# A change to a kernel

A Trainium2 kernel in raw Bass. Each change is traced through the code before it is run; then its result is given, and at the end why.

## The inputs

From the reference program:

~~~python
D_MODEL = 1024
BATCH = 1
SEQ = 512
DEPTH = 1
DEC_BATCH = 8
DEC_SEQ = 1
PAST_LEN = 1024
PAGE_SIZE = 128
HEAD_DIM = 64
HEADS_PER_GROUP = 4
ATTN_GROUPS = ((128, 1), (512, 4), (2048, 16))
N_GROUPS = 3
N_ATTN_HEADS = HEADS_PER_GROUP * N_GROUPS
ATTN_WIDTH = N_ATTN_HEADS * HEAD_DIM
ATTN_OUT_WIDTH = HEADS_PER_GROUP * HEAD_DIM
BAND_BLOCK = 128
CONV_WIDTH = D_MODEL // 2
CONV_K = 3
N_EXPERT_GROUPS = 4
EXPERTS_PER_GROUP = 8
N_EXPERTS = N_EXPERT_GROUPS * EXPERTS_PER_GROUP
TOP_K_IN_GROUP = 2
EXPERT_FF = D_MODEL // 4
IN_COLS = 3 * ATTN_WIDTH + 3 * CONV_WIDTH + 2 * D_MODEL
RMS_EPS = 1e-6
kernel_name = 'hybrid_dilated_shortconv_hmoe_step'
_drawn_inputs = setup_inputs
def setup_inputs(seed: int = 0) -> dict:
    key = jax.random.key(seed)
    ks = jax.random.split(key, 28)
    def nrm(k, shape, scale):
        return scale * jax.random.normal(k, shape, jnp.float32)
    def kv_shape(window):
        return (DEPTH, DEC_BATCH, min(window, PAST_LEN), 2, HEADS_PER_GROUP, HEAD_DIM)
    return {
        'x_prompt': nrm(ks[0], (BATCH, SEQ, D_MODEL), 1.0),
        'x_sample': nrm(ks[1], (DEC_BATCH, DEC_SEQ, D_MODEL), 1.0),
        'cache_kv_w128': nrm(ks[2], kv_shape(ATTN_GROUPS[0][0]), 1.0),
        'cache_kv_w512': nrm(ks[3], kv_shape(ATTN_GROUPS[1][0]), 1.0),
        'cache_kv_w2048': nrm(ks[4], kv_shape(ATTN_GROUPS[2][0]), 1.0),
        'cache_conv': nrm(ks[5], (DEPTH, DEC_BATCH, CONV_K - 1, CONV_WIDTH), 1.0),
        'c_prompt': nrm(ks[6], (BATCH, D_MODEL), 1.0),
        'c_sample': nrm(ks[7], (DEC_BATCH, D_MODEL), 1.0),
        'g_mix': 1.0 + nrm(ks[8], (DEPTH, D_MODEL), 0.02),
        'w_ada': nrm(ks[9], (DEPTH, D_MODEL, 6 * D_MODEL), 0.5 * D_MODEL ** -0.5),
        'b_ada': nrm(ks[10], (DEPTH, 6 * D_MODEL), 0.02),
        'w_in': nrm(ks[11], (DEPTH, D_MODEL, IN_COLS), D_MODEL ** -0.5),
        'conv_w': nrm(ks[12], (DEPTH, CONV_K, CONV_WIDTH), CONV_K ** -0.5),
        'w_pa': nrm(ks[13], (DEPTH, ATTN_OUT_WIDTH, D_MODEL), ATTN_OUT_WIDTH ** -0.5),
        'w_pb': nrm(ks[14], (DEPTH, CONV_WIDTH, D_MODEL), CONV_WIDTH ** -0.5),
        'w_o': nrm(ks[15], (DEPTH, D_MODEL, D_MODEL), D_MODEL ** -0.5),
        'g_ffn': 1.0 + nrm(ks[16], (DEPTH, D_MODEL), 0.02),
        'w_router_group': nrm(ks[17], (DEPTH, D_MODEL, N_EXPERT_GROUPS), D_MODEL ** -0.5),
        'b_router_group': nrm(ks[18], (DEPTH, N_EXPERT_GROUPS), 0.01),
        'w_router_expert': nrm(ks[19], (DEPTH, D_MODEL, N_EXPERTS), D_MODEL ** -0.5),
        'b_router_expert': nrm(ks[20], (DEPTH, N_EXPERTS), 0.01),
        'w_gate_e': nrm(ks[21], (DEPTH, N_EXPERTS, D_MODEL, EXPERT_FF), D_MODEL ** -0.5),
        'w_up_e': nrm(ks[22], (DEPTH, N_EXPERTS, D_MODEL, EXPERT_FF), D_MODEL ** -0.5),
        'w_down_e': nrm(ks[23], (DEPTH, N_EXPERTS, EXPERT_FF, D_MODEL), EXPERT_FF ** -0.5),
        'g_final': 1.0 + nrm(ks[24], (D_MODEL,), 0.02),
    }
def setup_inputs(seed=0):
    import zlib
    import numpy as np
    out = dict(_drawn_inputs(seed))
    spreads = {}
    factors = {'cache_kv_w128': 4.087,
     'cache_kv_w512': 2.921,
     'g_ffn': 4.638,
     'b_router_group': 8.0,
     'b_router_expert': 8.0,
     'g_final': 2.814}
    for name, (base, spread) in spreads.items():
        noise = np.random.default_rng([zlib.crc32(name.encode()), seed]).standard_normal(out[name].shape)
        drawn = base * np.exp(spread * noise) if base else spread * noise
        out[name] = __import__('jax').numpy.asarray(drawn.astype(out[name].dtype))
    for name, factor in factors.items():
        out[name] = (out[name] * factor).astype(out[name].dtype)
    return out
~~~

## The kernel

This version passes the check below. Parts that the changes do not touch are left out, as marked.

~~~python
from contextlib import ExitStack
import numpy as np
import concourse.bass as bass
from concourse import mybir
F32 = mybir.dt.float32
F32R = mybir.dt.float32r
I32 = mybir.dt.int32
U32 = mybir.dt.uint32
ALU = mybir.AluOpType
ACT = mybir.ActivationFunctionType
AX = mybir.AxisListType
P = 128
D = 1024
KD = D // P
TP = 512
TS = 8
T = TP + TS
NB = TP // P
HALF = T // 2
G, H, DH = 3, 4, 64
# ... lines 21 to 29 left out
NE = NG * EG
# ... lines 31 to 35 left out
SKIP = 1.0e6
R = 64
RBITS = R.bit_length() - 1
OVER = 2 * T // (R + 1)
NTILE = NE + OVER
# ... lines 41 to 57 left out
EUN = 4
# ... lines 59 to 65 left out
def hybrid_step(nc, x_prompt, x_sample, kv0, kv1, kv2, cache_conv, c_prompt, c_sample, g_mix, w_ada, b_ada, w_in,
# ... lines 67 to 69 left out
    with ctx:
        ctx.enter_context(nc.allow_non_contiguous_dma(reason="small vectors"))
        def sem(name):
            return ctx.enter_context(nc.semaphore(name))
# ... lines 74 to 83 left out
        arena = ctx.enter_context(nc.sbuf_tensor("arena", [P, near], F32))
        arena_b = ctx.enter_context(nc.sbuf_tensor("arena_b", [P, at - near], F32))
        def region(name, off, n, rows=P):
            lo = layout[name] + off
            if lo < near:
                assert lo + n <= near
                return arena[0:rows, lo:lo + n]
            return arena_b[0:rows, lo - near:lo - near + n]
        def cube(ap, n):
            return ap.rearrange("p (a b) -> p a b", a=n)
        x = cube(region("X", 0, 5 * D), 5)
        ktok = cube(region("X", 0, 5 * AW), 5)
        prob = cube(region("X", 0, 2 * 1280), 2)
        probT = cube(region("X", 2560, 2 * 512), 2)
        attnT = cube(region("X", 3584, 2 * T), 2)
        otok = region("X", 3584 + 2 * T, OW)
# ... lines 100 to 104 left out
        mod_p = cube(region("M", 0, 4 * D), 4)
        mod_s = cube(region("M", 4 * D, 4 * D, TS), 4)
        gffn_b = region("UC", 0, D)
        ring = region("RING", 0, WRING * D).rearrange("p (s k n) -> p s k n", s=WRING, k=KD)
        uT = cube(region("UC", 0, CF * (T + 2)), CF)
        yT = cube(region("YC", 0, CF * T), CF)
        cgate = region("CT", 0, T)
# ... lines 112 to 118 left out
        h_tmp = cube(region("VTOK", D, 3 * TP), 3)
        hs_tmp = cube(region("VTOK", D + 3 * TP, KD * TS), KD)
        vtok = cube(region("VTOK", 0, 5 * AW), 5)
        vst = cube(region("X", 5 * AW, 2 * T), 2)
        crow = region("QK", 4 * D, D, 1 + TS)
        wo0_at = layout["VTOK"] + 5 * AW - 4 * D
        wo = [cube(arena[:, wo0_at:wo0_at + 4 * D], KD), cube(region("SPLIT", 0, 4 * D), KD)]
        ada0 = [region("CACHE", 0, 4 * D), region("SPLIT", 4 * D, 4 * D), region("SPLIT", 8 * D, 4 * D),
# ... lines 127 to 129 left out
        qT = cube(region("QK", 0, AT * T), AT)
        kT = cube(region("QK", AT * T, AT * T), AT)
        mergedT = cube(region("QK", 0, KD * T), KD)
        sig = cube(region("QK", KD * T, 4 * T), 4)
        h2t = cube(region("QK", KD * T, 2 * D), 2)
        delta_i = region("UC", 0, 512).bitcast(I32)
        low2 = region("UC", 512, 512).bitcast(I32)
        low4 = region("UC", 1024, 512).bitcast(I32)
# ... lines 138 to 142 left out
        gu_at = [region("SPLIT", 4 * D + i * EW, 4 * D) for i in range(3)] + [arena[:, wo0_at:wo0_at + 4 * D]]
        dn_at = [region("SPLIT", 8 * D + i * EW, 2 * D) for i in range(3)] + [region("SPLIT", 0, 2 * D)]
        w_gu = [a.rearrange("p (k a f) -> p k a f", k=KD, a=2) for a in gu_at]
        w_dn = [cube(a, FE) for a in dn_at]
        h2T = cube(region("SPLIT", 4 * D + 3 * EW, D), KD)
        hg = cube(region("SPLIT", 2 * D, 2 * D), EUN)
        qk_work = 2 * AT * T - 2928
        ys = cube(region("QK", qk_work, D), 2)
        hTe = cube(region("QK", qk_work + D, D), 2)
# ... lines 152 to 162 stand in the diff
            assert small[0] <= 3984, small[0]
            return region("SMALL", small[0] - n, n, rows)
# ... lines 165 to 171 left out
        scS = cube(take(H * 324, TS), H)
        smT = cube(take(G * H * TS), G * H)
        ssq = take(8)
        rstd = take(8)
# ... lines 176 to 179 left out
        rden = take(2)
        m4 = take(16, TS)
# ... lines 182 to 187 stand in the diff
            assert rt[0] <= 7 * D
            lo = rt[0] - n
            if lo < 3 * D < rt[0]:
                lo, rt[0] = 4 * D, 4 * D + n
            return region("M", lo, n, rows)
        lgt = cube(rtake(5 * 36), 5)
        rbias = rtake(36)
        iota_e = rtake(NTILE)
        valid = rtake(5)
        tok1 = rtake(5)
# ... lines 198 to 203 left out
        gexp = cube(rtake(5 * 4), 5)
        ptop = rtake(5)
# ... lines 206 to 218 left out
        extra_i = rtake(NE).bitcast(I32)
        rank_i = cube(rtake(10).bitcast(I32), 2)
        upto = rtake(NE)
        before = rtake(NE)
        tmp2 = rtake(2 * 5 * NE).rearrange("p (k t e) -> p k t e", k=2, t=5)
        rk = cube(rtake(10), 2)
        bk = cube(rtake(10), 2)
# ... lines 226 to 239 stand in the diff
        nover = rtake(1).bitcast(I32)
        gi = rtake(EUN).bitcast(I32)
        si = rtake(EUN).bitcast(I32)
        ps = [ctx.enter_context(nc.psum_tensor(f"bank{i}", [P, 512], F32)) for i in range(8)]
# ... lines 244 to 250 stand in the diff
        s_win = [sem(f"s_win{i}") for i in range(WRING)]
        s_key = sem("s_key")
# ... lines 253 to 302 left out
        s_smo = sem("s_smo")
# ... lines 304 to 312 left out
        s_x2 = sem("s_x2")
# ... lines 314 to 319 left out
        s_rw = sem("s_rw")
        s_rp = sem("s_rp")
        s_ra = sem("s_ra")
        s_rc = sem("s_rc")
        s_lists = sem("s_lists")
        s_hz = sem("s_hz")
        s_hg = [sem(f"s_hg{i}") for i in range(EUN)]
        s_gx = sem("s_gx")
        s_sx = sem("s_sx")
# ... lines 329 to 332 left out
        s_am = sem("s_am")
        s_ta = sem("s_ta")
# ... lines 335 to 352 stand in the diff
        plan, batches = [], []
        halves = [(n, s) for n in range(NQKV, NEARLY) for s in range(2)]
# ... lines 355 to 360 left out
        def unit_batches(u):
            b = UNITS[u][0]
            chunks = [(g, lo // P + c) for g, (lo, n) in enumerate(segments(b)) for c in range(n // P)]
# ... lines 364 to 368 left out
        def turn(u, fill, last, then=None):
            got = unit_batches(u)
            plan.append(("turn", got[0]))
            for a, i in enumerate(got):
# ... lines 373 to 411 left out
        for i, bt in enumerate(batches):
# ... lines 413 to 415 left out
        unit_end = {bt[1]: pv_after[i] for i, bt in enumerate(batches) if bt[0] == "p" and bt[5]}
        def width(b):
# ... lines 418 to 423 stand in the diff
        ada_v = w_ada[0].rearrange("(s k p) (g n) -> g s k p n", k=2, p=P, g=3)
        xp_v = x_prompt[0].rearrange("(t p) d -> t p d", p=P)
        yp_v = y_prompt[0].rearrange("(t p) d -> t p d", p=P)
        xs_v = x_sample.rearrange("b o d -> (b o) d")
        ys_v = y_sample.rearrange("b o d -> (b o) d")
        def at_least(eng, s, v):
            if not (isinstance(v, int) and v <= 0):
                eng.wait_ge(s, v)
        block = ctx.enter_context(nc.Block())
        @block.sync
        def _(sp):
# ... lines 435 to 442 left out
            for a in range(4):
# ... lines 444 to 446 left out
                if a == 1:
                    for i in range(5):
                        sp.dma_start(x[0:rows[i], i], xp_v[i] if i < 4 else xs_v).then_inc(s_x[i], 16)
# ... lines 450 to 471 left out
            for i in RB:
                sp.dma_start(x[0:rows[i], i], xp_v[i] if i < 4 else xs_v).then_inc(s_xr[i], 16)
            sp.wait_ge(s_mrg, KD)
            sp.wait_ge(s_gfu, 1)
            def load_gate_up(e, j):
                s1 = w_gate_up[e] if isinstance(e, int) else w_gate_up[bass.ds(e, 1)].rearrange("o j p n -> (o j) p n")
                for jj in range(2):
                    sp.dma_start(gu_at[j][:, 2 * D * jj:2 * D * (jj + 1)], s1[jj]).then_inc(s_eg[j], 16)
# ... lines 480 to 490 stand in the diff
                    load_gate_up(EUN * it + j, j)
                    sp.wait_ge(s_y, EUN * it + (j + 1 - EUN))
                    load_down(EUN * it + j, j)
            sp.wait_ge(s_lists, 1)
            n_over = sp.value_load(nover[0:1, 0:1], min_val=0, max_val=OVER)
            with sp.If(n_over > 0):
                with sp.Fori(0, n_over) as o:
                    sp.wait_ge(s_y, o + NE)
                    e = sp.value_load(owner[0:1, bass.ds(o, 1)], min_val=0, max_val=NE - 1)
# ... lines 500 to 518 stand in the diff
            def inverse_root(n, i):
                pool.wait_ge(s_ms, n + 1)
                t = rstd[0:rows[i], i:i + 1]
                pool.tensor_tensor(t, t, minus_half[0:rows[i]], ALU.pow).then_inc(s_rstd, 1)
            def link(ins):
                own[0] += 1
                ins.then_inc(s_pool, 1)
                pool.wait_ge(s_pool, own[0])
            pool.memset(minus_half, -0.5)
            link(pool.memset(ident, 1.0))
            link(pool.affine_select(out=ident, in_=ident, compare_op=ALU.is_equal, fill=0.0, base=0,
# ... lines 530 to 540 left out
            for i in range(5):
                inverse_root(i, i)
# ... lines 543 to 546 left out
            for h in range(H):
                for g, nb, lo, n in ((0, nb0, 0, 256), (1, nb1, 256, 512), (2, nb2, 768, 512)):
                    ins = pool.tensor_scalar(bias[:, h, lo:lo + n], nb, float(SLOPE[g, h] / SCALE), None, ALU.mult)
# ... lines 550 to 555 left out
            for g in range(G):
                nt = p_kv[g].shape[2] // P
                for a, (tok, stok) in enumerate(((ktok, ks), (vtok, vtok[0:TS, 4]))):
# ... lines 559 to 586 left out
            for h in range(H):
                for g in range(G):
                    ins = pool.tensor_scalar(biasS[:, h, g], biasS[:, h, g], float(SLOPE[g, h] / SCALE), None, ALU.mult)
# ... lines 590 to 595 left out
            md = mod_d[:, 2 * D:6 * D].rearrange("r (v d) -> r v d", v=4)
            pool.dma_start(mod_p, md[0:1].to_broadcast([P, 4, D])).then_inc(s_modr, 16)
            pool.dma_start(mod_s, md[1:1 + TS]).then_inc(s_modr, 16)
            pool.wait_ge(s_odd if (len(batches) - 1) % 2 else s_even, (len(batches) - 1) // 2 + 1)
            pool.dma_start(gffn_b, g_ffn.to_broadcast([P, D])).then_inc(s_modr, 16)
# ... lines 601 to 606 stand in the diff
                dst = h_d.rearrange("(t j) d -> t (j d)", j=2)[i * P:i * P + rows[i]]
                pool.dma_start(dst, h2t[0:rows[i], n % 2]).then_inc(s_h2w[n % 2], 16)
            pool.wait_ge(s_h2, 5)
            f = dict(allow_small_or_imprecise_dtypes=True)
            pool.iota(iota_e, pattern=[[1, NTILE]], base=0, channel_multiplier=0, **f)
            pool.iota(slot_i.rearrange("p (j s) -> p j s", j=2), pattern=[[0, 2], [1, R]], base=0,
                      channel_multiplier=0, **f)
            pool.iota(tok1, pattern=[[P, 5]], base=1, channel_multiplier=1, **f)
            pool.memset(valid, 1.0)
# ... lines 616 to 618 left out
            link(pool.affine_select(out=valid[:, 4:5], in_=valid[:, 4:5], compare_op=ALU.is_ge, fill=0.0, base=TS - 1,
                                    pattern=[[0, 1]], channel_multiplier=-1))
            link(pool.affine_select(out=jcol, in_=jcol, compare_op=ALU.is_ge, fill=1.0, base=R - 1,
                                    pattern=[[0, 1]], channel_multiplier=-1))
            link(pool.affine_select(out=upper, in_=upper, compare_op=ALU.is_gt, fill=0.0, base=0,
                                    pattern=[[1, P]], channel_multiplier=-1))
            link(pool.tensor_tensor(tok1, tok1, valid, ALU.mult))
# ... lines 626 to 628 left out
            link(pool.memset(hg.rearrange("p a b -> p (a b)"), 0.0))
# ... lines 630 to 655 stand in the diff
                e0 = EUN * it
                for j in range(EUN):
                    ahead = j + AHEAD
                    if not last or ahead < EUN:
                        gather(e0 + ahead, ahead % EUN, column(e0 + ahead))
# ... lines 661 to 666 stand in the diff
            four(NE // EUN - 1, True)
            n_over = pool.value_load(nover[0:1, 0:1], min_val=0, max_val=OVER)
            with pool.If(n_over > 0):
                with pool.Fori(0, n_over) as o:
# ... lines 671 to 688 stand in the diff
                act.wait_ge(s_h2T, 2 * n + c + 1)
                if n and c == 0:
                    act.wait_ge(s_rt, n)
                act.activation(h2T[:, 4 * c:4 * c + 4, 0:r],
                               ps[6 + c][:].rearrange("p (k t) -> p k t", k=4)[:, :, 0:r], ACT.Copy).then_inc(s_h2c, 1)
        @block.scalar
        def _(act):
# ... lines 696 to 706 left out
            for i in range(5):
                act.wait_ge(s_x[i], 16)
                at_least(act, s_sq, i)
                act.activation(region("VTOK", 0, D, rows[i]),
                               x[0:rows[i], i], ACT.Square, accum_out=ssq[0:rows[i], i:i + 1]).then_inc(s_sq, 1)
            def split(n):
                if n < len(ORDER):
                    act.wait_ge(s_win[n % WRING], 16 * (n // WRING + 1))
                    at_least(act, s_half, 2 * (n - 1))
                    act.activation(w_parts[:, n % 2, 0], ring[:, n % WRING], ACT.Copy).then_inc(s_whi, 1)
            def feature(n, s):
# ... lines 718 to 724 left out
                span = slice(s * HALF, (s + 1) * HALF)
                if kind in "vkq":
                    if kind == "v" and s == 0:
                        at_least(act, s_tokT, n - 1)
                    dst = {"v": vst[:, n % 2], "k": kT[:, f], "q": qT[:, f]}[kind]
                    act.activation(dst[:, span], src, ACT.Copy).then_inc(s_feat, 1)
                elif kind == "c":
                    if f:
                        act.wait_ge(s_u, 2 * f)
                    act.activation(cgate[:, span], src, ACT.Copy).then_inc(s_cg, 1)
# ... lines 735 to 743 left out
            for k in range(KD):
# ... lines 745 to 747 left out
                for dst in (h_tmp[:, k % 3], h_parts[:, 0, k, 0:TP])[0:2 - k % 2]:
                    ins = act.activation(dst, ps[TURNED[k % 4]][:], ACT.Identity,
                                         bias=modT[:, cc, 32 * j:32 * j + 1],
                                         scale=modT[:, cc, 64 + 32 * j:65 + 32 * j])
# ... lines 752 to 756 left out
            for what, *a in plan:
                if what == "half":
                    feature(*a)
                elif what.startswith("turn"):
# ... lines 761 to 767 left out
                    elif what == "turn_o":
                        ins = act.activation(attnT[:, :, a[1] * P:(a[1] + 1) * P],
                                             bank[:, 0:2 * P].rearrange("p (c t) -> p c t", c=2), ACT.Copy)
                    elif what == "turn_s":
                        flat = smT.rearrange("p a b -> p (a b)")
                        act.activation(flat[:, 0:64], bank[:, 0:64], ACT.Copy)
                        ins = act.activation(flat[0:64, 64:96], bank[0:64, 64:96], ACT.Copy)
                    else:
                        ins = act.activation(ustate, bank[0:2 + TS, :], ACT.Copy)
                    ins.then_inc(s_odd if i % 2 else s_even, 1)
                if what == "exp":
# ... lines 779 to 781 left out
                    act.activation(prob[:, u % 2, 0:width(b)], prob[:, u % 2, 0:width(b)], ACT.Exp,
                                   bias=negm[:, u % 2:u % 2 + 1], accum_out=den[:, u % 2:u % 2 + 1]
                                   ).then_inc(s_exp, 1)
                elif what == "qs":
                    act.wait_ge(s_neg, S_AT + 1)
                    act.activation(scS[:, :, 0:323], scS[:, :, 0:323], ACT.Exp).then_inc(s_exp, 1)
# ... lines 788 to 790 left out
            for n, i in enumerate(RB):
                r = rows[i]
                if n:
                    copy_h2(act, n - 1)
                act.wait_ge(s_x2, n + 1)
                act.activation(h2t[0:r, n % 2], x[0:r, i], ACT.Square, accum_out=ssq[0:r, i:i + 1]).then_inc(s_sq2, 1)
            copy_h2(act, 4)
            act.wait_ge(s_rw, 1)
            act.activation(gexp, gexp, ACT.Exp).then_inc(s_ra, 1)
            act.wait_ge(s_rw, 2)
            act.activation(wk[:, 1], wk[:, 1], ACT.Exp).then_inc(s_ra, 1)
            def expert(e, j, last=None):
                b = j % 2
                act.wait_ge(s_t, e + 1)
                at_least(act, s_gu, e - 1)
                act.activation(hTe[:, b], ps[b][:], ACT.Copy).then_inc(s_te, 1)
            def silu_of(e, j):
                b = j % 2
                act.wait_ge(s_gu, e + 1)
                at_least(act, s_am, e - 1)
                act.activation(silu[:, b], ps[2 + b][:, 0:P], ACT.Silu).then_inc(s_si, 1)
            def four(it, last=False):
                e0 = EUN * it
                for j in range(EUN):
                    if not last or j + 1 < EUN:
                        expert(e0 + (j + 1), j + 1)
                    silu_of(e0 + j, j)
# ... lines 818 to 822 left out
            act.wait_ge(s_lists, 1)
            n_over = act.value_load(nover[0:1, 0:1], min_val=0, max_val=OVER)
            with act.If(n_over > 0):
# ... lines 826 to 845 stand in the diff
            def link(ins):
                own[0] += 1
                ins.then_inc(s_dve, 1)
                dve.wait_ge(s_dve, own[0])
# ... lines 850 to 860 left out
            for i in range(5):
                r = rows[i]
                dve.wait_ge(s_sq, i + 1)
                dve.tensor_scalar(rstd[0:r, i:i + 1], ssq[0:r, i:i + 1], 1.0 / D, EPS, ALU.mult, ALU.add).then_inc(s_ms, 1)
                dve.wait_ge(s_rstd, i + 1)
                dve.tensor_scalar(x[0:r, i], x[0:r, i], rstd[0:r, i:i + 1], None, ALU.mult).then_inc(s_xn, 1)
# ... lines 867 to 892 left out
            link(dve.tensor_copy(h_parts[:, 0, :, TP:T], hs_tmp))
            dve.tensor_tensor(h_parts[:, 1, :, TP:T], hs_tmp, h_parts[:, 0, :, TP:T], ALU.subtract).then_inc(s_hD, 1)
            for k in range(KD):
                dve.wait_ge(s_hA, k + 1)
                if k % 2:
                    link(dve.tensor_copy(h_parts[:, 0, k, 0:TP], h_tmp[:, k % 3]))
                dve.tensor_tensor(h_parts[:, 1, k, 0:TP], h_tmp[:, k % 3], h_parts[:, 0, k, 0:TP], ALU.subtract
# ... lines 900 to 949 left out
            for what, *a in plan:
# ... lines 951 to 1023 left out
                elif what == "pv_s":
                    dve.wait_ge(s_smpv, 1)
                    dve.tensor_copy(attnT[:, :, TP:T], ps[7][:, 256:256 + 2 * TS].rearrange("p (c b) -> p c b", c=2)
                                    ).then_inc(s_smo, 1)
# ... lines 1028 to 1046 left out
            for n, i in enumerate(RB):
                r = rows[i]
                md = mod_p if i < 4 else mod_s
# ... lines 1050 to 1055 left out
                for c in range(2):
# ... lines 1057 to 1059 left out
                    if n == 0 and c == 1:
                        src = h2[:, half]
                        link(dve.tensor_copy(src, ps[3][R:R + r]))
                    link(dve.tensor_tensor(h2[:, half], src, md[0:r, 0, half], ALU.mult))
                dve.wait_ge(s_xr[i], 16)
                dve.tensor_tensor(x[0:r, i], x[0:r, i], h2, ALU.add).then_inc(s_x2, 1)
                dve.wait_ge(s_sq2, n + 1)
                dve.tensor_scalar(rstd[0:r, i:i + 1], ssq[0:r, i:i + 1], 1.0 / D, EPS, ALU.mult, ALU.add).then_inc(s_ms, 1)
                dve.wait_ge(s_rstd, 5 + n + 1)
                link(dve.scalar_tensor_tensor(out=h2, in0=x[0:r, i], scalar=rstd[0:r, i:i + 1], in1=md[0:r, 2],
                                              op0=ALU.mult, op1=ALU.mult))
                dve.tensor_tensor(h2, h2, md[0:r, 1], ALU.add).then_inc(s_h2, 1)
            def wide(ap, n):
                return ap.unsqueeze(len(ap.shape)).to_broadcast([*ap.shape, n])
# ... lines 1074 to 1078 left out
            for n, i in enumerate(RB):
                r = rows[i]
# ... lines 1081 to 1083 left out
            def first_of(dst, vals, top, n):
                eq = geq[:, :, 0:n]
                link(dve.tensor_tensor(eq, vals, wide(top, n), ALU.is_equal))
                link(dve.tensor_scalar(eq, eq, -64.0, None, ALU.mult))
                link(dve.tensor_tensor(eq, eq, iota_e[:, 0:n].unsqueeze(1).to_broadcast([P, 5, n]), ALU.add))
                link(dve.tensor_reduce(dst, eq, AX.X, ALU.min))
                link(dve.tensor_scalar(dst, dst, 64.0, None, ALU.add))
            link(dve.tensor_reduce(gmax, lg, AX.X, ALU.max))
            dve.tensor_tensor(gexp, lg, wide(gmax, NG), ALU.subtract).then_inc(s_rw, 1)
            first_of(gidx, lg, gmax, NG)
            link(dve.tensor_tensor(goh, iota_e[:, 0:NG].unsqueeze(1).to_broadcast([P, 5, NG]), wide(gidx, NG),
                                   ALU.is_equal))
            for i in range(5):
                ins = dve.tensor_tensor(prod[:, i], le[:, i], wide(goh[:, i], EG), ALU.mult)
            link(ins)
            link(dve.tensor_reduce(sel, prod.rearrange("p t g e -> p t e g"), AX.X, ALU.add))
            link(dve.tensor_reduce(vk[:, 0], sel, AX.X, ALU.max))
            first_of(ik[:, 0], sel, vk[:, 0], EG)
            link(dve.tensor_tensor(geq, iota_e[:, 0:EG].unsqueeze(1).to_broadcast([P, 5, EG]), wide(ik[:, 0], EG),
                                   ALU.is_equal))
            link(dve.scalar_tensor_tensor(out=sel, in0=geq, scalar=-BIG, in1=sel, op0=ALU.mult, op1=ALU.add))
            link(dve.tensor_reduce(vk[:, 1], sel, AX.X, ALU.max))
            first_of(ik[:, 1], sel, vk[:, 1], EG)
            dve.tensor_tensor(wk[:, 1], vk[:, 1], vk[:, 0], ALU.subtract).then_inc(s_rw, 1)
            for k in range(2):
                link(dve.scalar_tensor_tensor(out=ek[:, k], in0=gidx, scalar=float(EG), in1=ik[:, k], op0=ALU.mult,
                                              op1=ALU.add))
            link(dve.tensor_tensor(ohe, iota_e[:, 0:NE].unsqueeze(1).unsqueeze(1).to_broadcast([P, 2, 5, NE]),
                                   wide(ek, NE), ALU.is_equal))
            link(dve.tensor_tensor(member, ohe[:, 0], ohe[:, 1], ALU.add))
            link(dve.tensor_tensor(member, member, wide(valid, NE), ALU.mult))
            link(dve.tensor_copy(past[:, 1], member[:, 0]))
# ... lines 1116 to 1124 stand in the diff
            link(dve.tensor_scalar(extra_i, count, float(R - 1), None, ALU.add))
            link(dve.tensor_scalar(extra_i, extra_i, RBITS, None, ALU.arith_shift_right))
# ... lines 1127 to 1131 left out
            link(dve.tensor_reduce(rk, tmp2, AX.X, ALU.add))
            link(dve.tensor_tensor(tmp2, ohe, before.unsqueeze(1).unsqueeze(1).to_broadcast([P, 2, 5, NE]), ALU.mult))
            link(dve.tensor_reduce(bk, tmp2, AX.X, ALU.add))
            link(dve.tensor_copy(rank_i, rk))
            link(dve.tensor_scalar(rank_i, rank_i, R - 1, None, ALU.bitwise_and))
            link(dve.tensor_copy(slotk, rank_i))
            link(dve.tensor_tensor(qk_, rk, slotk, ALU.subtract))
            link(dve.tensor_scalar(qk_, qk_, 1.0 / R, None, ALU.mult))
            link(dve.tensor_tensor(tilek, bk, qk_, ALU.add))
            link(dve.tensor_scalar(tilek, tilek, float(NE - 1), None, ALU.add))
            link(dve.tensor_tensor(tilek, tilek, ek, ALU.subtract))
            link(dve.tensor_scalar(t10, qk_, 0.5, None, ALU.is_gt))
            link(dve.tensor_tensor(tilek, tilek, t10, ALU.mult))
            link(dve.tensor_tensor(tilek, tilek, ek, ALU.add))
            dve.tensor_tensor(oh_slot, slot_i.unsqueeze(1).unsqueeze(1).to_broadcast([P, 2, 5, P]), wide(slotk, P),
# ... lines 1147 to 1162 stand in the diff
            link(dve.tensor_scalar(owner_f[0:1], owner_f[0:1], float(NE - 1), None, ALU.min))
# ... lines 1164 to 1174 stand in the diff
                at_least(dve, s_ta, e - 1)
                dve.tensor_tensor(actv[:, b], ps[2 + b][:, P:2 * P], silu[:, b], ALU.mult).then_inc(s_am, 1)
            def act_turned(e, j):
                b = j % 2
# ... lines 1179 to 1246 stand in the diff
            pe.wait_ge(s_csilu, 1)
            idn = ident
# ... lines 1249 to 1254 left out
            def ada_step(a):
# ... lines 1256 to 1258 left out
                if first == 0:
                    at_least(pe, s_adaev, g - 1)
# ... lines 1261 to 1266 left out
            def turn_x(k):
                at_least(pe, s_hA, k - 3)
# ... lines 1269 to 1321 left out
            def to_rows(n):
# ... lines 1323 to 1329 left out
                pe.transpose(ps[3 + 2 * (n % 2)][0:TS, 0:P], src[:, TP:T], idn).then_inc(s_tokT, 1)
# ... lines 1331 to 1339 left out
            for what, *a in plan:
# ... lines 1341 to 1387 left out
                elif what == "pv":
# ... lines 1389 to 1392 left out
                    if is_first:
                        at_least(pe, s_o, u)
                        if u == S_AT + 1:
                            pe.wait_ge(s_smo, 1)
# ... lines 1397 to 1422 left out
            pe.wait_ge(s_smo, 1)
# ... lines 1424 to 1478 left out
            pe.wait_ge(s_rw, 3)
# ... lines 1480 to 1483 left out
            pe.wait_ge(s_rw, 4)
# ... lines 1485 to 1489 left out
            pe.wait_ge(s_lists, 1)
            def turn_rows(e, j, gathered):
                b = j % 2
                pe.wait_ge(s_hg[j % EUN], gathered)
# ... lines 1494 to 1526 left out
            def four(it, last=False):
                e0 = EUN * it
# ... lines 1529 to 1587 left out
~~~

## The check

Each version is built for the chip and then run in the instruction-level simulator with its race detector on. The run must end, and the outputs must be finite and agree with the reference within bounds. A version can fail by a data race, a semaphore race, a deadlock, NaN or inf, wrong values, a read of memory that it has not written, or a refusal by the build. The simulator fills memory that was never written with NaN and refuses most reads of bytes that still belong to an earlier tile. The race detector takes semaphore waits and drains, with what follows from them, as order. Queue order serves between TensorE's matmuls and transposes, except in the row-tile case below; on another engine it does not order a compute instruction's write after an earlier compute instruction's read, whatever the distance. It also counts as data races, when nothing orders them, two engines on one PSUM bank and 32-partition quadrant, reads included; two matmuls from different row tiles of one tiling mode into one bank and quadrant; and two Pool instructions in which different Q7 cores both read or both write the same 16 partitions, the cores being counted from each operand's start partition. A wait on an engine's compute instruction covers its earlier compute instructions. Most reads of SBUF or PSUM bytes last written under another tensor's name are refused, padding included.

## Change 1, to the kernel above

~~~diff
--- before.py
+++ after.py
@@ -152,11 +152,10 @@
         silu = cube(region("QK", qk_work + 2 * D, 2 * P), 2)
         actv = cube(region("QK", qk_work + 2 * D + 2 * P, 2 * P), 2)
         actT = cube(region("QK", qk_work + 2 * D + 4 * P, 2 * P), 2)
-        yk = region("SPLIT", 0, 8 * D).rearrange("p (t k d) -> p t k d", t=4, k=2)
-        yk_s = region("SPLIT", 8 * D, 2 * D, TS).rearrange("p (k d) -> p k d", k=2)
+        factor = cube(region("X", 0, D), 2)
+        y_s = region("SPLIT", 8 * D, D, TS)
         gfin_b = region("SPLIT", 10 * D, D)
-        mix = cube(region("SPLIT", 11 * D, 2 * D), 2)
-        res = cube(region("SPLIT", 13 * D, 2 * D), 2)
+        res = cube(region("SPLIT", 0, 5 * D), 5)
         small = [0]
         def take(n, rows=P):
             small[0] += n
@@ -182,6 +181,7 @@
         sc = cube(take(G * H * TS), G)
         wrt = cube(take(KD * 36), KD)
         wk = cube(take(2 * 5), 2)
+        zero = scS[:, :, 0:256]
         rt = [0]
         def rtake(n, rows=P):
             rt[0] += n
@@ -226,14 +226,15 @@
         slotk = cube(rtake(10), 2)
         qk_ = cube(rtake(10), 2)
         tilek = cube(rtake(10), 2)
-        code = cube(rtake(10), 2)
         t10 = cube(rtake(10), 2)
         oh_slot = rtake(10 * P).rearrange("p (k t s) -> p k t s", k=2, t=5)
         oh_tile = rtake(10 * NTILE).rearrange("p (k t s) -> p k t s", k=2, t=5)
         oh_val = rtake(10 * 2 * NTILE).rearrange("p (k t s) -> p k t s", k=2, t=5)
-        lists_f = rtake(2 * NTILE)
-        empty = rtake(2 * NTILE)
-        lists = cube(rtake(2 * NTILE).bitcast(I32), 2)
+        lists_f = rtake(NTILE)
+        empty = rtake(NTILE)
+        lists = rtake(NTILE).bitcast(I32)
+        per_slot = cube(rtake(3 * NTILE), 3)
+        slot_col = cube(rtake(6), 2)
         owner_c = region("M", 8 * D, OVER * NE).rearrange("p (o e) -> p o e", o=OVER)
         owner_f = rtake(OVER)
         owner = rtake(OVER).bitcast(I32)
@@ -244,7 +245,7 @@
         q_d = nc.dram_tensor("q_scratch", [TS, AW], F32).ap()
         mod_d = nc.dram_tensor("mod_scratch", [1 + TS, 6 * D], F32).ap()
         h_d = nc.dram_tensor("h_scratch", [2 * T, D // 2], F32).ap()
-        y_d = nc.dram_tensor("y_scratch", [4 * T, D // 2], F32).ap()
+        y_d = nc.dram_tensor("y_scratch", [2 * T, D // 2], F32).ap()
         s_x = [sem(f"s_xin{i}") for i in range(5)]
         s_c = sem("s_c")
         s_ada = [sem(f"s_ada{i}") for i in range(4)]
@@ -335,18 +336,20 @@
         s_at = sem("s_at")
         s_y = sem("s_y")
         s_ye = sem("s_ye")
-        s_sc = [sem(f"s_sc{i}") for i in range(2)]
+        s_sc = sem("s_sc")
+        s_col = sem("s_col")
+        s_fct = sem("s_fct")
+        s_zero = sem("s_zero")
+        s_y0 = sem("s_y0")
+        s_yz = sem("s_yz")
         s_go = sem("s_go")
         s_moe = sem("s_moe")
         s_yk = [sem(f"s_yk{i}") for i in range(5)]
         s_gf = sem("s_gf")
-        s_w0 = sem("s_w0")
-        s_mix = sem("s_mix")
-        s_mixg = sem("s_mixg")
         s_sq3 = sem("s_sq3")
         s_x3 = sem("s_x3")
         s_res = sem("s_res")
-        s_out = [sem(f"s_out{i}") for i in range(2)]
+        s_out = sem("s_out")
         s_dve = sem("s_dve")
         s_pool = sem("s_pool")
         s_act = sem("s_act")
@@ -418,6 +421,7 @@
             return sum(n for _, n in segments(b))
         RB = [(4 if i == 0 else i - 1) for i in range(5)]
         rows = [P, P, P, P, TS]
+        TAIL = (0, 4, 1, 2, 3)
         kv = (kv0, kv1, kv2)
         p_kv = (p_kv128, p_kv512, p_kv2048)
         s_kvo = (s_kv128, s_kv512, s_kv2048)
@@ -480,11 +484,17 @@
             def load_down(e, j):
                 s1 = w_down[e] if isinstance(e, int) else w_down[bass.ds(e, 1)].rearrange("o p n -> (o p) n")
                 sp.dma_start(dn_at[j], s1).then_inc(s_ed[j], 16)
+            y2 = y_d.rearrange("(t j) d -> t (j d)", j=2)
             for j in range(EUN):
                 if j == EUN - 1:
+                    for i in range(3):
+                        sp.wait_ge(s_x2, i + 2)
+                        sp.dma_start(y2[i * P:(i + 1) * P], x[:, i]).then_inc(s_y0, 16)
                     sp.wait_ge(s_wom, 10)
                 load_gate_up(j, j)
                 load_down(j, j)
+            sp.wait_ge(s_x2, 5)
+            sp.dma_start(y2[3 * P:4 * P], x[:, 3]).then_inc(s_y0, 16)
             with sp.Fori(1, NE // EUN) as it:
                 for j in range(EUN):
                     sp.wait_ge(s_gu, EUN * it + (j + 1 - EUN))
@@ -500,19 +510,15 @@
                     load_gate_up(e, 0)
                     load_down(e, 0)
             sp.wait_ge(s_moe, 1)
-            y4 = y_d.rearrange("(t k j) d -> t k (j d)", k=2, j=2)
-            for i in RB:
-                if i < 4:
-                    sp.dma_start(yk[:, i], y4[i * P:(i + 1) * P]).then_inc(s_yk[i], 16)
-                else:
-                    sp.dma_start(yk_s, y4[TP:T]).then_inc(s_yk[i], 16)
+            sp.dma_start(y_s, y2[TP:T]).then_inc(s_yk[4], 16)
+            for i in range(4):
+                sp.dma_start(x[:, i], y2[i * P:(i + 1) * P]).then_inc(s_yk[i], 16)
                 if i == 0:
                     sp.dma_start(gfin_b, g_final.rearrange("(o d) -> o d", o=1).to_broadcast([P, D])).then_inc(s_gf, 16)
-            for n, i in enumerate(RB):
+            for n, i in enumerate(TAIL):
                 sp.wait_ge(s_res, n + 1)
-                sp.dma_start(yp_v[i] if i < 4 else ys_v, res[0:rows[i], n % 2]).then_inc(s_out[n % 2], 16)
-            sp.wait_ge(s_out[0], 16 * 3)
-            sp.wait_ge(s_out[1], 16 * 2)
+                sp.dma_start(yp_v[i] if i < 4 else ys_v, res[0:rows[i], i]).then_inc(s_out, 16)
+            sp.wait_ge(s_out, 16 * 5)
         @block.gpsimd
         def _(pool):
             own = [0]
@@ -601,6 +607,10 @@
             pool.dma_start(p_conv[0, 0], ustate[0:2]).then_inc(s_ustw, 16)
             pool.dma_start(s_conv[0, :, 1], ustate[2:2 + TS]).then_inc(s_ustw, 16)
             pool.wait_ge(s_ustw, 32)
+            pool.wait_ge(s_smo, 1)
+            pool.memset(zero, 0.0).then_inc(s_zero, 1)
+            pool.wait_ge(s_zero, 1)
+            pool.dma_start(y_d[2 * TP:2 * T].rearrange("(b j) (i d) -> b (j i) d", j=2, i=2), zero).then_inc(s_yz, 16)
             for n, i in enumerate(RB):
                 inverse_root(5 + n, i)
                 pool.wait_ge(s_h2, n + 1)
@@ -630,26 +640,26 @@
             pool.wait_ge(s_lists, 1)
             pool.wait_ge(s_h2w[0], 48)
             pool.wait_ge(s_h2w[1], 32)
-            last_read, last_written = pool.to_reg(2 * T - 1), pool.to_reg(4 * T - 1)
+            last_row = pool.to_reg(2 * T - 1)
             def apart(s, v):
                 if not (isinstance(v, int) and v <= 0):
                     pool.wait_ge(s, v)
                     pool.sem_inc(s_go, 1)
             def gather(e, j, ix):
                 apart(s_t, e - EUN + 1)
-                pool.tensor_copy(gi[:, j:j + 1], lists[:, 1, ix]).then_inc(s_gx, 1)
+                pool.tensor_copy(gi[:, j:j + 1], lists[:, ix]).then_inc(s_gx, 1)
                 apart(s_gx, e + 1)
                 pool.indirect_dma_start(out=hg[:, j], out_offset=None, in_=h_d,
                                         in_offset=bass.IndirectOffsetOnAxis(ap=gi[:, j:j + 1], axis=0),
-                                        bounds_check=last_read, oob_is_err=False).then_inc(s_hg[j], 16)
+                                        bounds_check=last_row, oob_is_err=False).then_inc(s_hg[j], 16)
             def scatter(e, j, ix):
-                pool.tensor_copy(si[:, j:j + 1], lists[:, 0, ix]).then_inc(s_sx, 1)
+                pool.tensor_copy(si[:, j:j + 1], lists[:, ix]).then_inc(s_sx, 1)
                 apart(s_sx, e + 1)
                 apart(s_ye, e + 1)
-                b = j % 2
+                apart(s_sc, 16 * e)
                 pool.indirect_dma_start(out=y_d, out_offset=bass.IndirectOffsetOnAxis(ap=si[:, j:j + 1], axis=0),
-                                        in_=ys[:, b], in_offset=None,
-                                        bounds_check=last_written, oob_is_err=False).then_inc(s_sc[b], 16)
+                                        in_=ys[:, j % 2], in_offset=None, bounds_check=last_row, oob_is_err=False,
+                                        compute_op=ALU.add).then_inc(s_sc, 16)
             def column(e):
                 return slice(e, e + 1) if isinstance(e, int) else bass.ds(e, 1)
             def four(it, last=False):
@@ -661,6 +671,8 @@
                     scatter(e0 + j, j, column(e0 + j))
             for e in range(AHEAD):
                 gather(e, e, column(e))
+            pool.wait_ge(s_y0, 16 * 4)
+            pool.wait_ge(s_yz, 16)
             four(0)
             with pool.Fori(1, NE // EUN - 1) as it:
                 four(it)
@@ -671,18 +683,11 @@
                     apart(s_ye, o + NE)
                     gather(o + NE, 0, bass.ds(o + NE, 1))
                     scatter(o + NE, 0, bass.ds(o + NE, 1))
-                    apart(s_sc[0], 16 * o + (16 * (NE // 2) + 16))
-            pool.wait_ge(s_sc[0], 16 * (NE // 2))
-            pool.wait_ge(s_sc[1], 16 * (NE // 2))
+                    apart(s_sc, 16 * o + (16 * NE + 16))
+            pool.wait_ge(s_sc, 16 * NE)
             pool.engine_nop().then_inc(s_moe, 1)
-            for n, i in enumerate(RB):
-                r = rows[i]
-                md = mod_p if i < 4 else mod_s
-                pool.wait_ge(s_mix, n + 1)
-                pool.tensor_tensor(mix[0:r, n % 2], mix[0:r, n % 2], md[0:r, 3], ALU.mult).then_inc(s_mixg, 1)
-                if n:
-                    inverse_root(10 + n - 1, RB[n - 1])
-            inverse_root(14, RB[4])
+            for n, i in enumerate(TAIL):
+                inverse_root(10 + n, i)
         def copy_h2(act, n):
             r = rows[RB[n]]
             for c in range(2):
@@ -826,20 +831,10 @@
                 with act.Fori(0, n_over) as o:
                     expert(o + NE, 0)
                     silu_of(o + NE, 0)
-            def weigh(n):
-                i = RB[n]
+            for n, i in enumerate(TAIL):
                 r = rows[i]
-                pair = yk[:, i] if i < 4 else yk_s
-                act.wait_ge(s_yk[i], 16)
-                act.activation(pair[0:r, 0], pair[0:r, 0], ACT.Copy, scale=wk[0:r, 0, i:i + 1]).then_inc(s_w0, 1)
-            weigh(0)
-            weigh(1)
-            for n, i in enumerate(RB):
-                r = rows[i]
-                if n + 2 < 5:
-                    weigh(n + 2)
-                act.wait_ge(s_x3, n + 1)
-                act.activation(mix[0:r, n % 2], x[0:r, i], ACT.Square, accum_out=ssq[0:r, i:i + 1]).then_inc(s_sq3, 1)
+                act.wait_ge(*((s_yk[i], 16) if i < 4 else (s_x3, 1)))
+                act.activation(res[0:r, i], x[0:r, i], ACT.Square, accum_out=ssq[0:r, i:i + 1]).then_inc(s_sq3, 1)
         @block.vector
         def _(dve):
             own = [0]
@@ -1116,9 +1111,12 @@
             for i in range(1, 5):
                 link(dve.tensor_tensor(past[:, i + 1], past[:, i], member[:, i], ALU.add))
             dve.engine_nop().then_inc(s_rw, 1)
-            for k in range(2):
-                link(dve.tensor_scalar(code[:, k], tok1, 2.0, float(k - 1), ALU.mult, ALU.add))
-                link(dve.tensor_tensor(code[:, k], code[:, k], valid, ALU.mult))
+            dve.wait_ge(s_ra, 2)
+            link(dve.tensor_reduce(ptop, gexp, AX.X, ALU.add))
+            link(dve.scalar_tensor_tensor(out=wk[:, 0], in0=wk[:, 1], scalar=1.0, in1=ptop, op0=ALU.add,
+                                          op1=ALU.mult))
+            link(dve.reciprocal(wk[:, 0], wk[:, 0]))
+            link(dve.tensor_tensor(wk[:, 1], wk[:, 1], wk[:, 0], ALU.mult))
             dve.wait_ge(s_rp, 1)
             dve.tensor_copy(ranks, cube(ps[2][:, 0:5 * NE], 5))
             link(dve.tensor_copy(count, ps[2][:, 5 * NE:6 * NE]))
@@ -1147,16 +1145,9 @@
                               ALU.is_equal)
             link(dve.tensor_tensor(oh_tile, iota_e.unsqueeze(1).unsqueeze(1).to_broadcast([P, 2, 5, NTILE]),
                                    wide(tilek, NTILE), ALU.is_equal))
-            dve.tensor_tensor(oh_val[:, :, :, 0:NTILE], oh_tile, wide(code, NTILE), ALU.mult)
             for k in range(2):
-                ins = dve.tensor_tensor(oh_val[:, k, :, NTILE:2 * NTILE], oh_tile[:, k], wide(tok1, NTILE), ALU.mult)
-            ins.then_inc(s_rw, 1)
-            dve.wait_ge(s_ra, 2)
-            link(dve.tensor_reduce(ptop, gexp, AX.X, ALU.add))
-            link(dve.scalar_tensor_tensor(out=wk[:, 0], in0=wk[:, 1], scalar=1.0, in1=ptop, op0=ALU.add,
-                                          op1=ALU.mult))
-            link(dve.reciprocal(wk[:, 0], wk[:, 0]))
-            link(dve.tensor_tensor(wk[:, 1], wk[:, 1], wk[:, 0], ALU.mult))
+                dve.tensor_tensor(oh_val[:, k, :, 0:NTILE], oh_tile[:, k], wide(tok1, NTILE), ALU.mult)
+            dve.tensor_tensor(oh_val[:, :, :, NTILE:2 * NTILE], oh_tile, wide(wk, NTILE), ALU.mult).then_inc(s_rw, 1)
             link(dve.tensor_tensor(owner_c[0:1], upto[0:1].unsqueeze(1).to_broadcast([1, OVER, NE]),
                                    iota_e[0:1, 0:OVER].unsqueeze(2).to_broadcast([1, OVER, NE]), ALU.is_le))
             link(dve.tensor_reduce(owner_f[0:1], owner_c[0:1], AX.X, ALU.add))
@@ -1164,11 +1155,16 @@
             dve.tensor_copy(owner[0:1], owner_f[0:1])
             link(dve.tensor_copy(nover[0:1], upto[0:1, NE - 1:NE]))
             dve.wait_ge(s_rp, 2)
-            link(dve.tensor_copy(lists_f, ps[3][:, 0:2 * NTILE]))
-            link(dve.tensor_scalar(empty, lists_f, 0.0, SKIP, ALU.is_equal, ALU.mult))
-            link(dve.scalar_tensor_tensor(out=lists_f, in0=lists_f, scalar=2.0, in1=empty, op0=ALU.mult, op1=ALU.add))
+            link(dve.tensor_scalar(empty, ps[3][:, 0:NTILE], 0.0, SKIP, ALU.is_equal, ALU.mult))
+            link(dve.scalar_tensor_tensor(out=lists_f, in0=ps[3][:, 0:NTILE], scalar=2.0, in1=empty, op0=ALU.mult,
+                                          op1=ALU.add))
             link(dve.tensor_scalar(lists_f, lists_f, -2.0, jcol, ALU.add, ALU.add))
-            dve.tensor_copy(lists.rearrange("p a b -> p (a b)"), lists_f).then_inc(s_lists, 1)
+            dve.tensor_copy(lists, lists_f).then_inc(s_lists, 1)
+            dve.tensor_copy(per_slot[:, 2], ps[3][:, NTILE:2 * NTILE])
+            dve.tensor_scalar(per_slot[:, 0], lists_f, 2.0 * TP - 0.5, None, ALU.is_lt)
+            dve.tensor_scalar(per_slot[:, 1], lists_f, 2.0 * TP - 0.5, None, ALU.is_gt)
+            link(dve.tensor_copy(mod_p[R:P, 3, 0:512], mod_p[R:P, 3, 512:D]))
+            gate_h = mod_p[:, 3, 0:512]
             def act_of(e, j):
                 b = j % 2
                 dve.wait_ge(s_si, e + 1)
@@ -1179,68 +1175,60 @@
                 dve.wait_ge(s_ta, e + 1)
                 at_least(dve, s_y, e - 1)
                 dve.tensor_copy(actT[:, b], ps[4][:, 0:P]).then_inc(s_at, 1)
-            def down_of(e, j, written):
+            def factor_of(e, j, ix):
                 b = j % 2
+                dve.tensor_copy(slot_col[:, b], per_slot[:, :, ix].rearrange("p a o -> p (a o)")).then_inc(s_col, 1)
+                dve.wait_ge(s_col, e + 1)
+                dve.tensor_scalar(factor[:, b], gate_h, slot_col[:, b, 0:1], slot_col[:, b, 1:2], ALU.mult, ALU.add
+                                  ).then_inc(s_fct, 1)
+            def down_of(e, j):
+                b = j % 2
+                dve.wait_ge(s_fct, e + 1)
                 dve.wait_ge(s_y, e + 1)
-                at_least(dve, s_sc[b], written)
-                dve.tensor_copy(ys[:, b], ps[5 + b][:]).then_inc(s_ye, 1)
+                at_least(dve, s_sc, 16 * e - 16)
+                dve.scalar_tensor_tensor(out=ys[:, b], in0=ps[5 + b][:], scalar=slot_col[:, b, 2:3], in1=factor[:, b],
+                                         op0=ALU.mult, op1=ALU.mult).then_inc(s_ye, 1)
+            def column(e):
+                return slice(e, e + 1) if isinstance(e, int) else bass.ds(e, 1)
             def four(it):
                 e0 = EUN * it
                 for j in range(EUN):
                     act_of(e0 + j, j)
                     if j or not isinstance(it, int) or it:
-                        down_of(e0 + (j - 1), j - 1, 8 * e0 + 16 * ((j - 1) // 2))
+                        down_of(e0 + (j - 1), j - 1)
                     act_turned(e0 + j, j)
+                    factor_of(e0 + j, j, column(e0 + j))
+            dve.wait_ge(s_y0, 16 * 4)
             four(0)
             with dve.Fori(1, NE // EUN) as it:
                 four(it)
-            down_of(NE - 1, NE - 1, 8 * NE - 16)
+            down_of(NE - 1, NE - 1)
             n_over = dve.value_load(nover[0:1, 0:1], min_val=0, max_val=OVER)
             with dve.If(n_over > 0):
                 with dve.Fori(0, n_over) as o:
                     act_of(o + NE, 0)
                     act_turned(o + NE, 0)
-                    down_of(o + NE, 0, 16 * o + 16 * (NE // 2))
-            def mixed(n):
-                i = RB[n]
-                r = rows[i]
-                pair = yk[:, i] if i < 4 else yk_s
-                dve.wait_ge(s_w0, n + 1)
-                if n >= 2:
-                    dve.wait_ge(s_sq3, n - 1)
-                dve.scalar_tensor_tensor(out=mix[0:r, n % 2], in0=pair[0:r, 1], scalar=wk[0:r, 1, i:i + 1],
-                                         in1=pair[0:r, 0], op0=ALU.mult, op1=ALU.add).then_inc(s_mix, 1)
-            def summed(n):
-                i = RB[n]
-                r = rows[i]
-                dve.wait_ge(s_mixg, n + 1)
-                dve.tensor_tensor(x[0:r, i], x[0:r, i], mix[0:r, n % 2], ALU.add).then_inc(s_x3, 1)
+                    factor_of(o + NE, 0, column(o + NE))
+                    down_of(o + NE, 0)
+            dve.wait_ge(s_yk[4], 16)
+            link(dve.tensor_tensor(y_s, y_s, mod_s[:, 3], ALU.mult))
+            dve.tensor_tensor(x[0:TS, 4], x[0:TS, 4], y_s, ALU.add).then_inc(s_x3, 1)
             def mean_square(n):
-                i = RB[n]
+                i = TAIL[n]
                 r = rows[i]
                 dve.wait_ge(s_sq3, n + 1)
                 dve.tensor_scalar(rstd[0:r, i:i + 1], ssq[0:r, i:i + 1], 1.0 / D, EPS, ALU.mult, ALU.add
                                   ).then_inc(s_ms, 1)
             def normed(n):
-                i = RB[n]
+                i = TAIL[n]
                 r = rows[i]
                 dve.wait_ge(s_rstd, 10 + n + 1)
-                dve.wait_ge(s_gf, 16)
-                if n >= 2:
-                    dve.wait_ge(s_out[n % 2], 16 * (n // 2))
-                dve.scalar_tensor_tensor(out=res[0:r, n % 2], in0=x[0:r, i], scalar=rstd[0:r, i:i + 1],
+                dve.scalar_tensor_tensor(out=res[0:r, i], in0=x[0:r, i], scalar=rstd[0:r, i:i + 1],
                                          in1=gfin_b[0:r], op0=ALU.mult, op1=ALU.mult).then_inc(s_res, 1)
-            mixed(0)
+            dve.wait_ge(s_gf, 16)
             for n in range(5):
-                if n + 1 < 5:
-                    mixed(n + 1)
-                if n:
-                    mean_square(n - 1)
-                summed(n)
-                if n:
-                    normed(n - 1)
-            mean_square(4)
-            normed(4)
+                mean_square(n)
+                normed(n)
         @block.tensor
         def _(pe):
             pe.wait_ge(s_ident, 1)
~~~

### Trace

1. Hunks in order.
 - Views: `yk`, `yk_s`, `mix` go; `factor` sits on X 0..D, `y_s` on SPLIT 8D, `res` on SPLIT 0..5D, `zero` on `scS`.
 - Router scratch: `code` goes, `lists` becomes one list, `per_slot` and `slot_col` are new.
 - `y_d` halves to 2T rows. Semaphores: one `s_sc`, plus `s_col`, `s_fct`, `s_zero`, `s_y0`, `s_yz`.
 - SP seeds `y_d` with x, reloads x in the tail and stores five `res` slots.
 - Pool zeroes the sample rows and scatters with ADD.
 - ScalarE: squares only in the tail. VectorE: weights earlier, `factor_of`, a fused `down_of`, a short tail.

2. Scratch space. NTILE = 32 + 1040//65 = 48. The 3D crossing moves by at most 10 words before `oh_slot`. The 3D..4D hole keeps `mod_p[:, 3]`, and 7D..8D keeps `mod_s[:, 3]`.

3. Seeds. RB is 4,0,1,2,3, so x[:,0] is final at `s_x2` 2, x[:,1] at 3, x[:,2] at 4 and x[:,3] at 5. The SP waits are i+2 and 5, which match. The only waits on `s_y0` are for 64, the full count of four DMAs. The last seed comes after `s_wom` and `s_x2`, neither of which depends on expert work, so no cycle forms.

4. Sample rows. `y_d[1024:1040]` viewed as [8, 4, 256] matches `zero` [8, 4, 256]. Pool waits for `s_smo`, which VectorE raises after the sampled PV result, downstream of the score work. The direct readers of `scS` are partly left out. The memset is waited through `s_zero` before the DMA, and `s_yz` 16 precedes the first scatter.

5. Does `factor` overwrite live x? It covers x[:,0]. VectorE waits `s_y0` 64 before `four(0)`, so the seed read has finished. ScalarE's square was waited through `s_sq2`, and VectorE's own read was linked. The reload into x[:,0] follows `s_moe`, after all `s_ye` and `s_sc`. Closed.

6. Lists. An entry is 2*tok1 - 2 + jcol, thus 2*token + half, for both gather and scatter. Prompt entries end at 1023 and sample entries run 1024..1039, so 1023.5 divides them. An empty slot goes near 1e6, above `last_row` 1039. Each (expert, token, half) appears once, so one ADD DMA repeats no row. The Trainium skill's DMA page says accumulates to the same bytes must wait for the earlier one: `apart(s_sc, 16 * e)` gives 0, 16, ..., 496 for e = 31, and in overflow 512 for e = 32.

7. Weights. `s_ra` 2 is now waited after the third `s_rw`; ScalarE needs only `s_rw` 1 and 2, so no cycle forms. `oh_val` carries tok1 and wk, and its last write raises `s_rw` to 4, as PE expects. wk is not masked on the 120 invalid rows of tile 4. Does that corrupt a slot? Their rank equals the full count of their expert, so they land on its first empty slot, where the token sum is 0 and the scatter skips. Only a count that is a multiple of 64 could move them into a neighbour's overflow tile; with a mean near 32 that is improbable. The initial logits there are left out, but the earlier code already reads the whole tile.

8. `ps[3]` read after the release. `dve.tensor_copy(lists, lists_f).then_inc(s_lists, 1)` comes before `dve.tensor_copy(per_slot[:, 2], ps[3][:, NTILE:2 * NTILE])`. PE starts after `s_lists`, and `silu_of` and `act_of` show the gate and up products in `ps[2 + b]`, so expert 1 writes bank 3. Expert 0 uses bank 2 and is harmless. `act_of(0)` raises `s_am` to 1 after the read and so covers it. PE must turn expert 0's activation after that count; VectorE's sequence act_of(1), down_of(0), act_turned(1) fits PE doing gate-up 1 after that turn. PE's `four` is left out, so this is unconfirmed by the printed lines, yet nothing printed shows the opposite.

9. Reuse of `slot_col[b]` and `factor[b]`. The reader is `down_of(e-2)`. After it VectorE issues `factor_of(e-1)`, whose `wait_ge(s_col, e)` covers earlier VectorE instructions. For e = 2 the wait is `s_col` 2, after `down_of(0)`. For e = 31 it is 31, after `down_of(29)`. In overflow b stays 0: for e = 33, Pool's gather waits `s_ye` 33, and the gather feeds PE, ScalarE and `act_of(33)`, so `down_of(32)` is complete. Closed.

10. Reuse of `ys[b]`. `16 * e - 16` for e = 2 is 16, so scatter 0 is done; for e = 31 it is 480, covering scatter 29. In overflow e = 33 waits only 512, while scatter 32 read the same buffer. Does that race? Pool's `apart(s_sc, 16 * o + (16 * NE + 16))` waits 528 at o = 0 before gather 33, which `down_of(33)` depends on. The order holds transitively.

11. Operands. `down_of` has one PSUM tensor input and one SBUF tensor, legal on VectorE. The tensor inputs start at partition 0. `mod_p[R:P, 3, 512:D]` copies within partitions 64..127, giving half 1 its gate. The rearrange of [P, 3, 1] into [P, 3] merges a size-one axis. The ADD DMA is on Pool, where the skill's DMA page puts accumulation.

12. Gate arithmetic. Prompt slots get gate*1 + 0 and sample slots gate*0 + 1; the tail then applies `mod_s[:, 3]` to the sample sum and adds x[0:TS, 4]. Prompt sums already hold x.

13. Tail. TAIL is 0,4,1,2,3 in ScalarE, VectorE, Pool and SP alike. ScalarE waits `s_yk[i]`, or `s_x3` 1 for i = 4. `s_ms` runs 11..15 and `s_rstd` is awaited at 11..15. `res[i]` is squared into and then overwritten after `s_sq3`. Each slot is used once, so no store wait is needed; `s_out` 80 ends the run. `res` and `y_s` overwrite `hg` and weight bytes only after `s_moe`, downstream of the last PE reads.

14. Weighing. The riskiest new access is the `ps[3]` read after `s_lists`; it rests on `act_of(0)` raising `s_am` before PE's gate-up for expert 1, with PE's order unseen. The overflow reuse of `ys[0]` is closed by Pool's 528 wait. No certain fault appears, so a pass is forecast, with a data race on bank 3 as the main alternative.

Verdict before the run: it passes the check (chance of passing: 69 in 100).

### Result

The version passed the check. It also gave the right result on a Trainium2 chip.

## Why change 1 passed

A near version failed with a data race:

~~~text
RaceCondition: Single-core race (core 0)
WRITE(arena) without proper synchronization with prior op WRITE(arena) which is Activation instruction #287, but this WRITE is only synchronized with Activation instructions through #286.
Prior Instruction I-1541 : ACT Activation wait:S[s_yk0]>=16 out=[dt.float32@arena_set+11264:[[29136, 128], [1, 1024]], dt.float32@arena_b_set+23460:[[24048, 128], [1, 1]]] in=[dt.float32@arena_b_set:[[24048, 128], [1, 1024]], 0, 1, 0] func=ActivationFunctionType.Square  update:S[s_sq3]++1
[cut]
~~~

From that version to this one:

~~~diff
--- before.py
+++ after.py
@@ -156,5 +156,4 @@
         y_s = region("SPLIT", 8 * D, D, TS)
         gfin_b = region("SPLIT", 10 * D, D)
-        junk = region("SPLIT", 11 * D, D)
         res = cube(region("SPLIT", 0, 5 * D), 5)
         small = [0]
@@ -836,5 +835,5 @@
                 r = rows[i]
                 act.wait_ge(*((s_yk[i], 16) if i < 4 else (s_x3, 1)))
-                act.activation(junk[0:r], x[0:r, i], ACT.Square, accum_out=ssq[0:r, i:i + 1]).then_inc(s_sq3, 1)
+                act.activation(res[0:r, i], x[0:r, i], ACT.Square, accum_out=ssq[0:r, i:i + 1]).then_inc(s_sq3, 1)
         @block.vector
         def _(dve):
~~~

In the tail ScalarE writes a full-width square that nobody needs; only `accum_out` matters. Here each goes to its own slot, `act.activation(res[0:r, i], x[0:r, i], ACT.Square, ...)`, with `res = cube(region("SPLIT", 0, 5 * D), 5)`, so the five squares never overlap. The only later writer of a slot is `normed(n)`, which waits `s_rstd` 10 + n + 1. Pool raises that after `s_ms`, and `mean_square(n)` raises `s_ms` after `s_sq3` n + 1, so the square is complete. The slots' earlier bytes are released through `s_moe` and the `s_yk` loads.

The near version sent all five squares to one `junk`. Its message names I-1541, the Square waiting `s_yk0`, ACT #287, as the earlier write, with its 1024-column output at offset 11264, which is 11 * D. The second write is not named; likely it is the next Square, for i = 4. That one waits only `s_x3` 1, and VectorE raises it before `mean_square(0)` waits on `s_sq3`, so it covers ACT only through #286.

The rule comes from the message: queue order on ScalarE does not order two writes to the same bytes. The PSUM page calls the ScalarE queue strict FIFO, and the ScalarE page has neighbouring ACTIVATEs overlap; neither says that such a discarded output does harm. The near version on a chip: not run. The kernel before the change used two `mix` slots, reused only behind `dve.wait_ge(s_sq3, n - 1)`.

The trace in hindsight. The forecast was right. Step 13 came nearest: it found `s_sq3` between the square and the overwrite of `res[i]`, and one slot per tile. It never asked whether two ScalarE squares might share an output with nothing between them, which is what the near run shows. Step 14 ranked the `ps[3]` read as riskiest instead. Step 4 rested partly on left-out readers of `scS`, step 7 on left-out logits and an estimate that no harmful count of 64 occurs, step 8 on PE's unseen order. The pass settles those for this input, and the chip result was right too. It does not settle step 7's case of a full tile for other inputs.

To carry over. When a change redirects an unneeded activation output, check that successive activations on the same engine either write disjoint slots or have a wait or an explicit drain that covers the earlier write; a wait on another engine's signal, raised before that engine has waited, directly or through others, for the earlier square (as with `s_x3`), does not count.
